# A change to a kernel

A Trainium2 kernel in raw Bass. Each change is traced through the code before it is run; then its result is given, and at the end why.

## The inputs

From the reference program:

~~~python
D_MODEL = 1024
BATCH = 1
SEQ = 512
DEPTH = 1
N_META = 16
GRID_W = 64
Q_BLOCK = 128
ROPE_THETA = 10000.0
MLA_HEADS = 4
Q_LORA = 256
KV_LORA = 128
NOPE_DIM = 128
ROPE_DIM = 64
V_DIM = 128
QK_DIM = NOPE_DIM + ROPE_DIM
GQA_HEADS = 4
GQA_KV_HEADS = 2
GQA_DIM = 128
AXIAL_HALF = GQA_DIM // 2
MLA_WIDTH = MLA_HEADS * V_DIM
GQA_WIDTH = GQA_HEADS * GQA_DIM
MIX_WIDTH = MLA_WIDTH + GQA_WIDTH
IN_SPLITS = (Q_LORA, KV_LORA, ROPE_DIM, GQA_HEADS * GQA_DIM, GQA_KV_HEADS * GQA_DIM, GQA_KV_HEADS * GQA_DIM)
IN_COLS = sum(IN_SPLITS)
IN_OFFSETS = tuple(int(o) for o in np.cumsum(IN_SPLITS)[:-1])
N_EXPERTS = 32
TOP_K = 4
D_FF = D_MODEL
SWIGLU_LIMIT = 7.0
SWIGLU_ALPHA = 1.702
RMS_EPS = 1e-6
LN_EPS = 1e-5
DEEPNORM_ALPHA = (2.0 * DEPTH) ** 0.25
DEEPNORM_BETA = (8.0 * DEPTH) ** -0.25
CHUNK = 64
N_PREV_CHUNKS = 8
BAND = (N_PREV_CHUNKS + 1) * CHUNK
HEAD_DIM = 64
H_A = 8
H_B = 4
V_DIM_B = 2 * HEAD_DIM
W_A = H_A * HEAD_DIM
QK_B = H_B * 2 * HEAD_DIM
REL_CLIP = 128
def setup_inputs(seed=0):
    out = dict(first_inputs(seed))
    for name, value in second_inputs(seed + 1).items():
        if name != "x":
            out[name + "_2"] = value
    return out
def setup_inputs(seed=0):
    import zlib
    import numpy as np
    out = dict(_drawn_inputs(seed))
    spreads = {}
    factors = {'b_router': 3.862,
     'b_gate_up': 8.0,
     'b_down': 5.836,
     'b_gate_2': 6.491,
     'rel_bias_2': 3.876,
     'lambda_q1_2': 8.0,
     'lambda_k1_2': 8.0,
     'lambda_q2_2': 64.0,
     'lambda_k2_2': 51.616,
     'subln_g_2': 5.459,
     'ln1_b_2': 2.712,
     'ln2_b_2': 2.797}
    for name, (base, spread) in spreads.items():
        noise = np.random.default_rng([zlib.crc32(name.encode()), seed]).standard_normal(out[name].shape)
        drawn = base * np.exp(spread * noise) if base else spread * noise
        out[name] = __import__('jax').numpy.asarray(drawn.astype(out[name].dtype))
    for name, factor in factors.items():
        out[name] = (out[name] * factor).astype(out[name].dtype)
    return out
~~~

## The kernel

This version passes the check below. Parts that the changes do not touch are left out, as marked.

~~~python
import math
from contextlib import ExitStack
import concourse.bass as bass
from concourse import mybir
F32 = mybir.dt.float32
I32 = mybir.dt.int32
U32 = mybir.dt.uint32
F32R = mybir.dt.float32r
ALU = mybir.AluOpType
ACT = mybir.ActivationFunctionType
AX = mybir.AxisListType
P = 128
D = 1024
KD = D // P
S = 512
NT = S // P
META = 16
# ... lines 18 to 25 left out
E, TOPK = 32, 4
T = 128
EMBED_ORDER = (4, 0, 1, 2, 3)
XTRA = (S * TOPK - E) // T
ITEMS = E + XTRA
LAST = E - 1
OVER = ITEMS + 1 - LAST
# ... lines 33 to 39 left out
SW = 4096
NW, NH = 3, 2
PIECES = 4
# ... lines 43 to 47 left out
DH = 64
# ... lines 49 to 53 left out
TWO_PI_PARTS = (6.28125, 0.0019350051879882812, 3.0199160695e-07)
CHAINS = {
# ... lines 56 to 62 stand in the diff
    "scores_psum": [("s_psum", 32), ("sa_psum", 32), ("sb_psum", 32)],
    "probs_psum": [("pT_psum", 32), ("pTa_psum", 32), ("pTb_psum", 16)],
# ... lines 65 to 73 left out
    "std_act": [("o_std", 2), ("ob_std", 1)],
    "ln_var": [("ln0_var", 5)] + [(f"ln{n}_var", 4) for n in range(1, 5)],
# ... lines 76 to 82 stand in the diff
    "inv_dve": [("inv", 32), ("inva", 16), ("b_inv", 16)],
# ... lines 84 to 92 stand in the diff
    "added": [("pos_in", 16)],
    "places_dve": [("placed", 4)],
# ... lines 95 to 108 left out
def build(nc, A, out):
    ctx = ExitStack()
    with ctx:
# ... lines 112 to 117 left out
        sem = Sems()
# ... lines 119 to 122 left out
        PS = ctx.enter_context(nc.psum_tensor("PS", [P, 8, 512], F32))
# ... lines 124 to 137 left out
        meta_i = sb("meta_i", [1, 32], I32)
        tl_i = sb("tl_i", [P, ITEMS + 1], I32)
        tl_c = sb("tl_c", [P, 1], I32)
        to_i = sb("to_i", [P, ITEMS + 1], I32)
        to_c = sb("to_c", [P, 1], I32)
        xs = sb("xs", [P, 720])
        ident, permG, permB, triu, ones = (cm[:, i, :] for i in range(5))
        EPS_LN, EPS_1, EPS_2, INV, SGN = (colc[:, i:i + 1] for i in range(5))
        TOKID1, PAD1, PMOD = colc[:, 6:10], colc[:, 10:11], colc[:, 11:12]
        def v(at, *shape, parts=P, of=act):
            n = 1
            for x in shape:
                n *= x
            a = of[0:parts, at:at + n]
            if len(shape) == 2:
                a = a.rearrange("p (a b) -> p a b", a=shape[0])
            if len(shape) == 3:
                a = a.rearrange("p (a b c) -> p a b c", a=shape[0], b=shape[1])
            return a
# ... lines 157 to 190 left out
        H1 = ring[:, 20480:24576].rearrange("p (t d) -> p t d", t=NT)
# ... lines 192 to 195 left out
        RT = 25600
# ... lines 197 to 202 left out
        gate = v(RT + 864, NT, TOPK)
        gsum = v(RT + 880, NT)
        grec = v(RT + 884, NT)
        rankp = v(RT + 888, NT * TOPK)
        slotf = v(RT + 904, NT * TOPK)
        itemf = v(RT + 920, NT * TOPK)
        cntc = v(RT + 936, 1, parts=E)
        xc = v(RT + 937, 1, parts=E)
        prec = v(RT + 938, 1, parts=E)
        xt2 = v(RT + 939, 3, parts=E)
        Fm = v(RT + 942, 32, parts=E)
        last_at = v(RT + 974, 1)
# ... lines 215 to 226 stand in the diff
        iotas = v(11776, P)
        GT = part(5120, NT, P, parts=3 * E)
        Gf3 = part(5744, NT, 3 * E)
        bd3 = part(3072, D, parts=3 * E)
        bd = v(4096, D, parts=3 * E)
# ... lines 232 to 234 left out
        yb = v(3072, D)
        aThi, aTlo = part(4096, 2, 4 * T), part(5120, 2, 4 * T)
        bias2 = part(6144, 2 * D)
        bgu = v(0, 2 * D, parts=2 * E)
        xThi, xTlo = part(8192, KD, T), part(9216, KD, T)
        xg = v(10240, D)
        selall = v(11264, ITEMS + 1)
        sel = part(11312, P)
        slot_gate = v(11440, ITEMS + 1)
# ... lines 244 to 307 left out
        def past(name, value):
            on, base = BASE.get(name, (name, 0))
            return sem[on], base + value
        def signal(name, by=1):
            given[name] = given.get(name, 0) + by
            return sem[BASE.get(name, (name, 0))[0]]
        def latest(name):
            return past(name, given[name])
        def put(name, b):
            on = signal(name)
            where[name, given[name]] = b
            return on
        def bank_of(name, n):
            return PS[:, where[name, n], :]
        @block.tensor
        def _(eng):
# ... lines 324 to 328 left out
            def mm(o, lhsT, rhs, first=True, last=True, **kw):
                return eng.matmul(o, lhsT, rhs, start=first, stop=last, **kw)
# ... lines 331 to 529 left out
            def project(g, t):
                eng.wait_ge(*past("oT_out", NT * g + t + 1))
                rows = slice(t * P, (t + 1) * P)
                for hf in range(2):
                    n, cols = 8 * g + 2 * t + hf, slice(hf * 512, (hf + 1) * 512)
# ... lines 535 to 556 left out
            def take(b, name, value):
                eng.wait_ge(*free[b])
                free[b] = past(name, value)
            def ranks(t):
                b = (5, 3, 4, 5)[t]
                take(b, "first_hot", 2 * t + 1)
                for s_ in range(t + 1):
                    if s_ == t:
                        eng.wait_ge(*past("tile_routed", 3 * t + 3))
                    ins = mm(PS[:, b, 0:E], triu if s_ == t else ones, Mm[:, s_, :], s_ == 0, s_ == t)
                ins.then_inc(put("rank_psum", b), 1)
            ranks(0)
            cur[0] = 0
            turn_tile(NT - 1)
# ... lines 571 to 595 stand in the diff
                eng.wait_ge(*past("token_hot", t + 1))
                for j in range(TOPK):
                    ins = mm(PS[:, 4, 0:2 * E], OHs[:, TOPK * t + j, :], listing[:, TOPK * t + j, :], t + j == 0,
                             t + j == NT + TOPK - 2)
            ins.then_inc(put("list_psum", 4), 1)
            def prefixes():
                eng.wait_ge(*past("extras", 1))
                take(5, "prefix_out", 2)
                mm(PS[:, 5, 0:E + 1], xc.to_broadcast([E, P]), triu[0:E, 0:E + 1])
                mm(PS[0:E, 5, 64:65], triu[0:E, 0:E], xc).then_inc(put("prefix_psum", 5), 1)
            def turn_gates():
                eng.wait_ge(*past("gates_split", 1))
                take(4, "gT_out", 1)
                for t in range(NT):
                    ins = eng.transpose(PS[0:3 * E, 4, t * P:(t + 1) * P], Gf3[:, t, :].bitcast(F32), ident)
                ins.then_inc(put("gT_psum", 4), 1)
            def extras_of():
                eng.wait_ge(*past("extra_of", 1))
# ... lines 614 to 631 stand in the diff
                                        gb[:, hh, :].rearrange("s (m j) -> s j m", j=4)[:, j, :], ident)
                ins.then_inc(sem[f"act_turned{hh}"], 1)
            eng.sem_inc(sem["down_used"], 4)
            def bf3(banks, lhs, c, kk, first, last, place=None, halves=range(2)):
                hi = W1hi[c % CS if place is None else place]
# ... lines 637 to 644 left out
            def base(n):
                t, hf = n // 2, n % 2
                if n == 0:
                    eng.wait_ge(*past("gT_out", 1))
# ... lines 649 to 651 left out
                mm(PS[:, b, :], GT[:, t, :], bd3[:, hf * 512:(hf + 1) * 512]).then_inc(put("base_psum", b), 1)
            def bias(hh, first):
                for n in range(2):
                    cols = slice((2 * hh + n) * 512, (2 * hh + n + 1) * 512)
                    ins = mm(PS[:, 2 * hh + n, :], sel, bias2[:, cols], first, not first)
                return ins
            def first_gate_up():
# ... lines 659 to 661 left out
                for c in range(8):
                    hh = c // 4
                    if c == 4:
                        eng.wait_ge(*past("bias_lo", 2))
# ... lines 666 to 670 left out
                    if c == 3:
                        eng.wait_ge(sem["sel_ready"], 1)
                        eng.wait_ge(*past("bias_lo", 1))
                        eng.wait_ge(*past("bias_padded", 1))
# ... lines 675 to 680 left out
                    if c >= 4:
                        base(2 * c - 8)
# ... lines 683 to 689 stand in the diff
                    eng.wait_ge(sem[f"lin_sat{hh}"], i)
                    eng.wait_ge(sem[f"glu_act{hh}"], i)
                    bias(hh, True)
                    for c in range(4 * hh, 4 * hh + 4):
                        eng.wait_ge(sem["low"], count_high(i, c))
                        for kk in range(2):
# ... lines 696 to 705 stand in the diff
                turn_rows()
            def turn_gated(i, hh):
# ... lines 708 to 710 left out
            def down(i):
                eng.wait_ge(sem["down_free"], i)
                for hh in range(2):
                    eng.wait_ge(sem[f"aT_low{hh}"], i)
                    for c in range(8 + 2 * hh, 10 + 2 * hh):
                        eng.wait_ge(sem["low"], count_high(i, c))
                        for kk in range(2):
                            j = 2 * (c % 2) + kk
                            ins = bf3(4, (aThi[:, hh, j * T:(j + 1) * T], aTlo[:, hh, j * T:(j + 1) * T]), c, kk,
                                      hh == 0 and j == 0, hh == 1 and j == 3)
                        ins.then_inc(sem["down_used"], 1)
                        if c == 10:
                            turn_gated(i, 0)
                turn_gated(i, 1)
            def last_gate_up(i, hh):
                eng.wait_ge(sem[f"lin_sat{hh}"], i)
                eng.wait_ge(sem[f"glu_act{hh}"], i)
                for n in range(2):
                    cols = slice((2 * hh + n) * 512, (2 * hh + n + 1) * 512)
                    mm(PS[:, 2 * hh + n, :], sel, bias2[:, cols], True, False)
                for c in range(4 * hh, 4 * hh + 4):
                    eng.wait_ge(sem["low"], count_last(i, "gate_up", c))
                    for kk in range(2):
                        k = 2 * (c % 4) + kk
                        ins = bf3(2 * hh, (xThi[:, k, :], xTlo[:, k, :]), c, kk, False, k == KD - 1,
                                  place_last("gate_up", c))
# ... lines 737 to 739 left out
                return bf3(4, (aThi[:, hh, j * T:(j + 1) * T], aTlo[:, hh, j * T:(j + 1) * T]), c, kk,
                           hh == 0 and j == 0, hh == 1 and j == 3, place_last(kind, c), **kw)
# ... lines 742 to 752 stand in the diff
            n_extra = eng.value_load(meta_i[0:1, 17:18], min_val=0, max_val=XTRA)
            with eng.Fori(0, XTRA) as o:
                with eng.If(o < n_extra):
                    gate_up(o + LAST)
                    down(o + LAST)
            final = n_extra + LAST
# ... lines 759 to 761 left out
            eng.wait_ge(sem["down_free"], final)
# ... lines 763 to 772 left out
            eng.wait_ge(sem["down_free"], final + 1)
# ... lines 774 to 873 left out
            def scores_a(q):
# ... lines 875 to 879 left out
                for e in range(2):
                    rows = slice(DH * e, DH * (e + 1))
# ... lines 882 to 1064 left out
        def _(eng):
# ... lines 1066 to 1142 left out
            n_extra = eng.value_load(meta_i[0:1, 17:18], min_val=0, max_val=XTRA)
# ... lines 1144 to 1203 left out
        def _(eng):
# ... lines 1205 to 1217 left out
            def centre(n):
                t = EMBED_ORDER[n]
                rows = P if t < NT else META
# ... lines 1221 to 1223 left out
            for n, t in enumerate(EMBED_ORDER):
                rows = P if t < NT else META
# ... lines 1226 to 1359 left out
            eng.wait_ge(*past("mix_psum", 16))
            def gate_exp(t):
                eng.wait_ge(*past("tile_routed", 3 * t + 2))
                A_(gate[:, t, :], v8[:, t, 0:TOPK], ACT.Exp, bias=grec[:, t:t + 1],
                          accum_out=gsum[:, t:t + 1]).then_inc(signal("gate_exp"), 1)
# ... lines 1365 to 1369 left out
            A_(small[:, 44:46], small[:, 42:44], ACT.Exp).then_inc(signal("lam_exp"), 1)
            eng.wait_ge(*past("logits_psum", NT))
            for t in range(NT):
                eng.wait_ge(*past("tile_routed", 3 * t + 3))
                A_(listing[:, TOPK * t:TOPK * (t + 1), 0:E], OH[:, TOPK * t:TOPK * (t + 1), :], ACT.Copy,
                   scale=TOKID1[:, t:t + 1]).then_inc(signal("token_hot"), 1)
            eng.wait_ge(*past("bias_one", 1))
            for hh in range(2):
# ... lines 1378 to 1389 stand in the diff
            def sigmoid(i, hh, again=True):
                eng.wait_ge(sem["gate_up_used"], 8 * i + (4 * hh + 4))
                if again:
                    eng.wait_ge(sem[f"glu_act{hh}"], i)
                gate_up = PS[:, 2 * hh:2 * hh + 2, :].rearrange("s b (m e) -> s b m e", e=2)
                A_(sg[:, hh, :].rearrange("s (b m) -> s b m", b=2), gate_up[:, :, :, 0], ACT.Sigmoid,
                   scale=1.702).then_inc(sem[f"sig_done{hh}"], 1)
            def act_high(i, hh):
                eng.wait_ge(sem[f"act_turned{hh}"], i)
                A_(aThi[:, hh, :], PS[:, 6 + hh, :], ACT.Copy).then_inc(sem[f"aT_high{hh}"], 1)
            def take_product(i):
                eng.wait_ge(sem["down_used"], 4 * i)
                eng.wait_ge(sem["added"], 16 * i - 16)
                A_(yb, PS[:, 4:6, :].rearrange("p a b -> p (a b)"), ACT.Copy,
                   scale=slot_gate[:, bass.ds(i - 2, 1)]).then_inc(sem["down_free"], 1)
            eng.sem_inc(sem["down_free"], 1)
            def item(i, second=False):
                if not second:
                    chunk_high(i, 0)
                chunk_high(i, 1)
                act_high(i, 0)
                chunk_high(i, 2)
                chunk_high(i, 3)
                act_high(i, 1)
                if not second:
                    take_product(i)
                for c in range(4, 8):
                    chunk_high(i, c)
                sigmoid(i, 0)
                for c in range(8, CH):
                    chunk_high(i, c)
                sigmoid(i, 1)
                rows_high(i + 1)
            eng.wait_ge(*past("prefix_psum", 1))
            A_(prefix, bank_of("prefix_psum", 1)[:, 0:E + 1], ACT.Copy).then_inc(signal("prefix_out"), 1)
            A_(prec, bank_of("prefix_psum", 1)[0:E, 64:65], ACT.Copy).then_inc(signal("prefix_out"), 1)
            chunk_high(0, 6, first=True)
            eng.wait_ge(*past("router_in", 80))
            eng.wait_ge(*past("list_psum", 1))
            A_(bd3, bd, ACT.Copy).then_inc(signal("bd_high"), 1)
            eng.wait_ge(*past("gated", 1))
# ... lines 1431 to 1440 stand in the diff
            item(1, second=True)
            with eng.Fori(2, LAST) as i:
                item(i)
            eng.wait_ge(sem["meta_ready"], 1)
            n_extra = eng.value_load(meta_i[0:1, 17:18], min_val=0, max_val=XTRA)
            with eng.Fori(0, XTRA) as o:
                with eng.If(o < n_extra):
                    item(o + LAST)
# ... lines 1449 to 1484 left out
            def split_piece(n, m):
                cols = slice(m * SW // PIECES, (m + 1) * SW // PIECES)
# ... lines 1487 to 1502 left out
            for m in range(PIECES):
                cols = slice(m * SW // PIECES, (m + 1) * SW // PIECES)
# ... lines 1505 to 1645 left out
            for t in range(NT):
                ln_std(4, t + 1, t)
                for hf in range(2):
                    cols = slice(hf * 512, (hf + 1) * 512)
# ... lines 1650 to 1653 left out
        def _(eng):
            ts, tt, stt = eng.tensor_scalar, eng.tensor_tensor, eng.scalar_tensor_tensor
# ... lines 1656 to 1690 left out
            def centring(n):
                t = EMBED_ORDER[n]
                rows = P if t < NT else META
# ... lines 1694 to 1729 left out
            def square(j):
                xs, _, need = job(j)
# ... lines 1732 to 1734 left out
                for m, x in enumerate(xs):
                    w = x.shape[1]
                    tok = tt(sqb[:, j % 2, m * S:m * S + w], x, x, ALU.mult)
                    if m == len(xs) - 1:
                        tok.then_inc(signal("squared"), 1)
            def scale(j):
                xs, gs, _ = job(j)
# ... lines 1742 to 1807 left out
            def take_heads(g, t):
                n, rows = NT * g + t + 1, slice(t * P, (t + 1) * P)
# ... lines 1810 to 1898 left out
            def first_hot(t):
                eng.wait_ge(*past("rank_psum", t + 1))
                eng.tensor_copy(R2[:, t, :], bank_of("rank_psum", t + 1)[:, 0:E]).then_inc(
                    signal("first_hot"), 1)
# ... lines 1903 to 1920 left out
            eng.tensor_reduce(rankp, picked, AX.X, ALU.add).then_inc(signal("dve_step"), 1)
# ... lines 1922 to 1931 left out
            def base(n):
# ... lines 1933 to 1935 left out
                stt(x, x, ALPHA, bank_of("base_psum", n + 1), ALU.mult, ALU.add).then_inc(signal("based"), 1)
            def swiglu(i, hh, again=True):
                eng.wait_ge(sem[f"sig_done{hh}"], i + 1)
                gate_up = PS[:, 2 * hh:2 * hh + 2, :].rearrange("s b (m e) -> s b m e", e=2)
# ... lines 1940 to 1947 left out
                stt(gb[:, hh, :], gb[:, hh, :], GLU_TOP, lb[:, hh, :], ALU.min, ALU.mult).then_inc(
                    sem[f"a_ready{hh}"], 1)
            def act_low(i, hh):
                eng.wait_ge(sem[f"aT_high{hh}"], i)
                tt(aTlo[:, hh, :], PS[:, 6 + hh, :], aThi[:, hh, :].bitcast(F32), ALU.subtract).then_inc(
                    sem[f"aT_low{hh}"], 1)
            def list_items():
                listed = bank_of("list_psum", 1)
                ts(pad, listed[:, 0:LAST], 0.0, PAD1, ALU.is_equal, ALU.mult).then_inc(signal("dve_step"), 1)
                eng.wait_ge(*latest("dve_step"))
# ... lines 1958 to 1964 stand in the diff
                ts(meta_i[0:1, 1:18], of[0:1, 0:17], float(LAST), None, ALU.min).then_inc(signal("over_named"), 1)
                ts(selall[:, LAST:ITEMS], of[:, 0:XTRA + 1], float(LAST), PMOD, ALU.min, ALU.is_equal).then_inc(
# ... lines 1967 to 1989 stand in the diff
                chunk_low(i, 2)
                chunk_low(i, 3)
                act_low(i, 1)
                for c in range(4, 8):
                    chunk_low(i, c)
# ... lines 1995 to 2002 stand in the diff
                chunk_low(0, c)
            swiglu(0, 0, again=False)
# ... lines 2005 to 2010 left out
            eng.wait_ge(*past("lam_exp", 1))
            tt(lamn, small[:, 45:46], small[:, 44:45], ALU.subtract).then_inc(signal("dve_step"), 1)
# ... lines 2013 to 2016 left out
            base(6)
# ... lines 2018 to 2025 stand in the diff
            with eng.Fori(0, XTRA) as o:
                with eng.If(o < n_extra):
                    item(o + LAST)
            final = n_extra + LAST
            def last_low(kind, c):
                eng.wait_ge(sem["high"], count_last(final, kind, c))
                tt(W1lo[c], W1[c], W1hi[place_last(kind, c)].bitcast(F32), ALU.subtract).then_inc(sem["low"], 1)
# ... lines 2033 to 2048 left out
            eng.tensor_copy(place_of, tl_c[:, :]).then_inc(signal("dve_step"), 1)
# ... lines 2050 to 2057 left out
            def split_piece(n, m):
                cols = slice(m * SW // PIECES, (m + 1) * SW // PIECES)
# ... lines 2060 to 2069 left out
            def low_product(n):
                eng.wait_ge(*past("y_hi", n + 1))
                cols = slice(n * 512, (n + 1) * 512)
# ... lines 2073 to 2104 left out
                eng.tensor_reduce(small[:, 32:34], e, AX.X, ALU.max).then_inc(signal("dve_step"), 1)
# ... lines 2106 to 2171 left out
            def heads_low(g, tiles=range(NT)):
                for t in tiles:
                    rows = o2_rows(t, g)
# ... lines 2175 to 2251 left out
        def _(eng):
# ... lines 2253 to 2303 left out
            eng.tensor_copy(maskb, hank.bitcast(I32)).then_inc(signal("pool_step"), 1)
# ... lines 2305 to 2318 left out
            eng.iota(iotas, [[1, P]], base=0, channel_multiplier=0, allow_small_or_imprecise_dtypes=True).then_inc(
                signal("iotas_in"), 1)
            eng.wait_ge(*latest("iotas_in"))
            eng.wait_ge(*past("sines", 2))
# ... lines 2323 to 2328 left out
            ts(selall[:, 0:LAST], iotas[:, 0:LAST], PMOD, None, ALU.is_equal).then_inc(signal("sel_made"), 1)
            eng.wait_ge(*latest("sel_made"))
            eng.tensor_copy(sel, selall[:, 0:1].to_broadcast([P, P])).then_inc(sem["sel_ready"], 1)
            eng.wait_ge(*past("bias_in", 32))
            up = bgu.rearrange("e (m t) -> e m t", t=2)[:, :, 1]
            ts(up, up, 1.0, None, ALU.add).then_inc(signal("bias_one"), 1)
            eng.wait_ge(*latest("bias_one"))
# ... lines 2336 to 2348 stand in the diff
            eng.wait_ge(*latest("pool_step"))
            tt(xc, xt2[:, 0:1], xt2[:, 1:2], ALU.add).then_inc(signal("pool_step"), 1)
            eng.wait_ge(*latest("pool_step"))
            tt(xc, xc, xt2[:, 2:3], ALU.add).then_inc(signal("extras"), 1)
            for t in range(NT):
                eng.wait_ge(*past(f"h1_{t}_out", 16))
            eng.wait_ge(*past("tokens_listed", 1))
            def gather(n):
                eng.sem_inc(sem["pool_passed"], 1)
                eng.tensor_copy(tl_c[:, :], tl_i[:, bass.ds(n, 1)]).then_inc(sem["rows_named"], 1)
                eng.wait_ge(sem["rows_named"], n)
                eng.sem_inc(sem["pool_passed"], 1)
# ... lines 2361 to 2366 stand in the diff
                    sem["sel_ready"], 1)
# ... lines 2368 to 2372 left out
            def count_past():
                eng.wait_ge(*past("prefix_out", 2))
                eng.tensor_copy(Fm[:, 16:17], xc).then_inc(signal("pool_step"), 1)
                tt(prec, prec, xc, ALU.add).then_inc(signal("pool_step"), 1)
                eng.wait_ge(*latest("pool_step"))
                ts(Fm[:, 0:16], iotas[0:E, 0:16], prec, None, ALU.is_ge).then_inc(signal("extra_of"), 1)
                ts(first_item, prefix[:, 0:E], float(LAST), None, ALU.add).then_inc(signal("pool_step"), 1)
                ts(last_at, prefix[:, E:E + 1], float(LAST), None, ALU.add).then_inc(signal("pool_step"), 1)
                eng.wait_ge(*latest("pool_step"))
                ts(first_item[:, LAST:E], first_item[:, LAST:E], last_at, -1.0, ALU.subtract, ALU.add).then_inc(
                    signal("pool_step"), 1)
                ts(beyond, R2, float(T), None, ALU.is_ge).then_inc(signal("pool_step"), 1)
                ts(more_past, R2, float(2 * T), None, ALU.is_ge).then_inc(signal("pool_step"), 1)
                eng.wait_ge(*latest("pool_step"))
                tt(tiles_past, beyond, more_past, ALU.add).then_inc(signal("pool_step"), 1)
# ... lines 2388 to 2390 left out
                tt(tiles_past, tiles_past, more_past, ALU.add).then_inc(signal("pool_step"), 1)
                tt(beyond, beyond, across(first_item), ALU.mult).then_inc(signal("pool_step"), 1)
                eng.wait_ge(*latest("pool_step"))
                tt(beyond, beyond, tiles_past, ALU.add).then_inc(signal("pool_step"), 1)
                ts(more_past, tiles_past, -float(T), None, ALU.mult).then_inc(signal("pool_step"), 1)
                eng.wait_ge(*latest("pool_step"))
                tt(more_past, more_past, R2, ALU.add).then_inc(signal("pool_step"), 1)
                ts(beyond[:, :, 0:LAST], beyond[:, :, 0:LAST], -1.0, None, ALU.add).then_inc(signal("pool_step"), 1)
                ts(beyond[:, :, LAST:E], beyond[:, :, LAST:E], last_at, None, ALU.add).then_inc(signal("pool_step"), 1)
                eng.wait_ge(*latest("pool_step"))
            def pick(x, to):
                for t in range(NT):
                    chosen = slice(TOPK * t, TOPK * (t + 1))
                    tt(picked[:, chosen, :], OH[:, chosen, :], x[:, t:t + 1, :].to_broadcast([P, TOPK, E]),
                       ALU.mult).then_inc(signal("pool_step"), 1)
                eng.wait_ge(*latest("pool_step"))
                n = E // 2
                while n > 1:
                    tt(picked[:, :, 0:n], picked[:, :, 0:n], picked[:, :, n:2 * n], ALU.add).then_inc(
                        signal("pool_step"), 1)
                    eng.wait_ge(*latest("pool_step"))
                    n //= 2
                tt(to.rearrange("p (k o) -> p k o", o=1), picked[:, :, 0:1], picked[:, :, 1:2], ALU.add).then_inc(
# ... lines 2414 to 2442 stand in the diff
                eng.tensor_copy(to_c[:, :], to_i[:, bass.ds(i - 2, 1)]).then_inc(sem["places_named"], 1)
                eng.wait_ge(sem["places_named"], i - 1)
# ... lines 2445 to 2453 stand in the diff
            def item(i):
                next_rows(i)
# ... lines 2456 to 2474 stand in the diff
            with eng.Fori(0, XTRA) as o:
                with eng.If(o < n_extra):
                    item(o + LAST)
            final = n_extra + LAST
            add_product(final)
            eng.wait_ge(sem["rows_in"], 16 * final)
            eng.sem_inc(sem["pool_passed"], 1)
            eng.tensor_copy(tl_c[:, :], to_i[:, bass.ds(final, 1)]).then_inc(sem["last_named"], 1)
            add_product(final + 1)
# ... lines 2484 to 2524 left out
def constants():
# ... lines 2526 to 2538 left out
    cols = np.zeros((P, 16), f)
# ... lines 2540 to 2542 left out
    cols[rot, 3] = inv[d[rot] % 8]
    cols[rot, 4] = np.where(d[rot] < 8, -1.0, 1.0)
# ... lines 2545 to 2583 left out
~~~

## The check

Each version is built for the chip and then run in the instruction-level simulator with its race detector on. The run must end, and the outputs must be finite and agree with the reference within bounds. A version can fail by a data race, a semaphore race, a deadlock, NaN or inf, wrong values, a read of memory that it has not written, or a refusal by the build. The simulator fills memory that was never written with NaN and refuses most reads of bytes that still belong to an earlier tile.

## Change 1, to the kernel above

~~~diff
--- before.py
+++ after.py
@@ -56,7 +56,7 @@
     "turned_psum": [("hT_psum", 9), ("oT_psum", 8), ("h1T_psum", 8), ("x2T_psum", 8), ("o2T_psum", 8),
                     ("x3T_psum", 8)],
     "product_psum": [("z_psum", 14), ("vg_psum", 5), ("qr_psum", 4), ("qn_psum", 4), ("kn_psum", 8), ("v_psum", 5),
-                     ("mix_psum", 16), ("rank_psum", 4), ("count_psum", 1), ("list_psum", 1),
+                     ("mix_psum", 16), ("rank_psum", 4), ("rows_psum", 2), ("count_psum", 1), ("list_psum", 1),
                      ("prefix_psum", 1), ("gT_psum", 1), ("base_psum", 8), ("extra_psum", 1), ("over_psum", 4), ("va2_psum", 4), ("qa2_psum", 4),
                      ("ka2_psum", 4), ("qb2_psum", 4), ("kb2_psum", 4), ("vb2_psum", 4),
                      ("mix2_psum", 8), ("ff2_psum", 16)],
@@ -76,7 +76,7 @@
     "ln_std": [("ln0_std", 5)] + [(f"ln{n}_std", 4) for n in range(1, 5)],
     "ln_out": [("ln0_out", 4)] + [(f"ln{n}_out", 4) for n in (1, 2, 3)] + [("ln4_out", 8)],
     "ln_gb": [(f"ln{n}_gb", 32) for n in range(5)],
-    "misc_act": [("sines", 2), ("gate_exp", 4), ("lam_exp", 1), ("count_out", 1), ("prefix_out", 2), ("gT_out", 1)],
+    "misc_act": [("sines", 2), ("gate_exp", 4), ("lam_exp", 1), ("rows_out", 2), ("count_out", 1), ("prefix_out", 2), ("gT_out", 1)],
     "partner_dve": [("rope_sin", 14), ("rope2_sin", 8)],
     "max_dve": [("max", 32), ("maxa", 16), ("maxb", 16)],
     "probs_dve": [("pT_out", 64), ("pTa_out", 16), ("pTb_out", 16)],
@@ -84,9 +84,9 @@
     "turned_gains": [("oT_out", 8), ("o2T_lo", 8)],
     "residual_dve": [("mix", 16), ("y_lo", 2), ("summed", 8), ("mix2", 8), ("ff_out", 16)],
     "routing_dve": [("lam_dot", 2), ("tile_routed", 3 * 4), ("based", 8)],
-    "lists_dve": [("first_hot", 8), ("list_hot", 8), ("tokens_listed", 1), ("places_listed", 1), ("gates_listed", 1),
-                  ("over_named", 3), ("over_listed", 3)],
-    "routing_pool": [("sel_made", 1), ("bias_one", 1), ("bias_padded", 1), ("bias_lo", 2), ("extras", 1), ("gated", 1),
+    "lists_dve": [("first_hot", 8), ("list_hot", 8), ("bias_lo", 2), ("gated", 1), ("tokens_listed", 1), ("places_listed", 1),
+                  ("gates_listed", 1), ("over_named", 3), ("over_halved", 1), ("over_summed", 1), ("over_listed", 3)],
+    "routing_pool": [("sel_made", 1), ("bias_one", 1), ("bias_padded", 1), ("extras", 1),
                      ("gates_split", 1), ("bd_low", 1), ("extra_of", 1), ("over_made", 4)],
     "lists_act": [("token_hot", 4), ("bias_hi", 2), ("bd_high", 1), ("gates_high", 2)],
     "biased_dve": [("sa_biased", 16), ("sb_masked", 16)],
@@ -215,12 +215,13 @@
         prefix = v(RT + 976, E + 1)
         R2 = v(11936, NT, E)
         Gf = v(12064, NT, E)
-        over_tok = v(11936, TOPK, 2 * OVER)
+        over_tok = [v(11936 + m * TOPK * 2 * OVER, TOPK, 2 * OVER) for m in range(2)]
         beyond, tiles_past, more_past = xs[:, 512:640].rearrange("p (t e) -> p t e", t=NT), v(RT + 512, NT, E), v(RT + 640, NT, E)
         picked = xs[:, 0:512].rearrange("p (k e) -> p k e", e=E)
         first_item = xs[:, 640:640 + E]
         pad, pad_over = xs[:, 672:672 + LAST], xs[:, 672 + LAST:672 + LAST + OVER]
-        over_hot = xs[:, 0:512].rearrange("p (k s) -> p k s", k=TOPK)
+        over_hot = [x.rearrange("p (k s) -> p k s", k=TOPK) for x in (xs[:, 0:512], v(RT, TOPK * P))]
+        over_half, over_sum = xs[:, 512:512 + 2 * OVER], xs[:, 512 + 2 * OVER:512 + 4 * OVER]
         OH0 = v(R0, NT, P)
         OHs = v(2048, NT * TOPK, P)
         listing = v(5120, NT * TOPK, 2 * E)
@@ -571,25 +572,30 @@
             ranks(1)
             router(NT - 1)
             ranks(2)
-            def first_rows(t):
-                eng.wait_ge(*past("first_hot", 2 * t + 2))
-                rows = H1[:, t, :].rearrange("s (p k) -> s k p", k=KD)
+            def first_rows(hf):
+                take(hf, "rows_out", hf + 1)
+                for t in range(NT):
+                    if hf == 0:
+                        eng.wait_ge(*past("first_hot", 2 * t + 2))
+                    ins = mm(PS[:, hf, :], OH0[:, t, :], H1[:, t, hf * 512:(hf + 1) * 512], t == 0, t == NT - 1)
+                    if hf == 0 and t == 0:
+                        ranks(3)
+                ins.then_inc(put("rows_psum", hf), 1)
+            def turn_rows():
                 for k in range(KD):
-                    b = 6 + k // 4
-                    if t == 0 and k % 4 == 0:
-                        eng.wait_ge(*free[b])
-                    ins = mm(PS[:, b, k % 4 * P:(k % 4 + 1) * P], rows[:, k, :], OH0[:, t, :], t == 0 and k % 4 == 0,
-                             t == NT - 1 and k % 4 == 3, skip_group_check=True)
-                return ins
+                    ins = eng.transpose(PS[:, 6 + k // 4, k % 4 * P:(k % 4 + 1) * P],
+                                        xg.rearrange("s (p k) -> s k p", k=KD)[:, k, :], ident)
+                ins.then_inc(sem["rows_turned"], 1)
             first_rows(0)
             first_rows(1)
-            ranks(3)
-            first_rows(2)
-            first_rows(3).then_inc(sem["rows_turned"], 1)
             take(3, "count_out", 1)
             for t in range(NT):
                 ins = mm(PS[0:E, 3, 0:1], Mm[:, t, :], ones[:, 0:1], t == 0, t == NT - 1)
             ins.then_inc(put("count_psum", 3), 1)
+            for b in (6, 7):
+                eng.wait_ge(*free[b])
+            eng.wait_ge(*past("rows_out", 2))
+            turn_rows()
             take(4, "gates_listed", 1)
             for t in range(NT):
                 eng.wait_ge(*past("list_hot", 2 * t + 2))
@@ -614,18 +620,11 @@
                 take(5, "over_named", 3)
                 mm(PS[:, 5, 0:XTRA + 2], ones[0:E, :], Fm[:, 0:XTRA + 2]).then_inc(put("extra_psum", 5), 1)
             def list_over(t):
-                if t == 0:
-                    take(4, "over_listed", 3)
                 eng.wait_ge(*past("over_made", t + 1))
                 for j in range(TOPK):
-                    ins = mm(PS[:, 4, 0:2 * OVER], over_hot[:, j, :], over_tok[:, j, :], t + j == 0,
-                             t + j == NT + TOPK - 2)
+                    ins = mm(PS[:, 4, 0:2 * OVER], over_hot[t % 2][:, j, :], over_tok[t % 2][:, j, :],
+                             t % 2 + j == 0, t % 2 + j == TOPK)
                 ins.then_inc(put("over_psum", 4), 1)
-            def turn_rows():
-                for k in range(KD):
-                    ins = eng.transpose(PS[:, 6 + k // 4, k % 4 * P:(k % 4 + 1) * P],
-                                        xg.rearrange("s (p k) -> s k p", k=KD)[:, k, :], ident)
-                ins.then_inc(sem["rows_turned"], 1)
             def turn_act(hh):
                 for j in range(4):
                     ins = eng.transpose(PS[:, 6 + hh, j * P:(j + 1) * P],
@@ -683,7 +682,7 @@
                         base(2 * c - 7)
                 eng.wait_ge(sem["rows_in"], 16)
                 turn_rows()
-            def gate_up(i, over=False):
+            def gate_up(i):
                 eng.wait_ge(sem["xT_low"], i + 1)
                 eng.wait_ge(sem["sel_ready"], i + 1)
                 for hh in range(2):
@@ -696,10 +695,12 @@
                             k = 2 * (c % 4) + kk
                             ins = bf3(2 * hh, (xThi[:, k, :], xTlo[:, k, :]), c, kk, False, k == KD - 1)
                         ins.then_inc(sem["gate_up_used"], 1)
-                        if over and c == 0:
+                        if isinstance(i, int) and i == 1 and c == 0:
                             extras_of()
-                        if over and c % 2 == 0:
-                            list_over(c // 2)
+                        if isinstance(i, int) and i > 1 and c == 6:
+                            eng.wait_ge(sem["down_free"], i)
+                            list_over(2 * i - 4)
+                            list_over(2 * i - 3)
                 eng.wait_ge(sem["rows_in"], 16 * i + 16)
                 eng.wait_ge(sem["aT_low0"], i)
                 eng.wait_ge(sem["aT_low1"], i)
@@ -742,11 +743,17 @@
             first_gate_up()
             turn_gated(0, 0)
             turn_gated(0, 1)
-            gate_up(1, over=True)
+            gate_up(1)
             for b in (4, 5):
                 eng.wait_ge(*free[b])
             down(1)
-            with eng.Fori(2, LAST) as i:
+            gate_up(2)
+            eng.wait_ge(*past("over_halved", 1))
+            down(2)
+            gate_up(3)
+            eng.wait_ge(*past("over_summed", 1))
+            down(3)
+            with eng.Fori(4, LAST) as i:
                 gate_up(i)
                 down(i)
             eng.wait_ge(sem["meta_ready"], 1)
@@ -1378,12 +1385,16 @@
                 cols = slice(hh * D, (hh + 1) * D)
                 A_(bias2[0:2 * E, cols], bgu[:, cols], ACT.Copy).then_inc(signal("bias_hi"), 1)
             chunk_high(0, 3, first=True)
-            eng.wait_ge(*past("count_psum", 1))
-            A_(cntc, bank_of("count_psum", 1)[0:E, 0:1], ACT.Copy).then_inc(signal("count_out"), 1)
+            for hf in range(2):
+                eng.wait_ge(*past("rows_psum", hf + 1))
+                A_(xg[:, hf * 512:(hf + 1) * 512], bank_of("rows_psum", hf + 1), ACT.Copy).then_inc(
+                    signal("rows_out"), 1)
             def rows_high(n):
                 eng.wait_ge(sem["rows_turned"], n + 1)
                 A_(xThi.rearrange("p k s -> p (k s)"), PS[:, 6:8, :].rearrange("p a b -> p (a b)"),
                    ACT.Copy).then_inc(sem["xT_high"], 1)
+            eng.wait_ge(*past("count_psum", 1))
+            A_(cntc, bank_of("count_psum", 1)[0:E, 0:1], ACT.Copy).then_inc(signal("count_out"), 1)
             rows_high(0)
             for c in range(4, CS):
                 chunk_high(0, c, first=True)
@@ -1431,10 +1442,10 @@
             for m in (0, 2):
                 A_(Gf3[:, :, m * E:(m + 1) * E], Gf, ACT.Copy).then_inc(signal("gates_high"), 1)
             chunk_high(0, 7, first=True)
+            sigmoid(0, 0, again=False)
             eng.wait_ge(*past("gT_psum", 1))
             A_(GT.rearrange("p a b -> p (a b)"), bank_of("gT_psum", 1)[0:3 * E, :], ACT.Copy).then_inc(
                 signal("gT_out"), 1)
-            sigmoid(0, 0, again=False)
             chunk_high(1, 0)
             sigmoid(0, 1, again=False)
             rows_high(1)
@@ -1958,7 +1969,7 @@
                 stt(to_i[:, 0:LAST], listed[:, 0:LAST], -1.0, pad, ALU.add, ALU.add).then_inc(
                     signal("places_listed"), 1)
                 eng.tensor_copy(slot_gate[:, 0:LAST], listed[:, E:E + LAST]).then_inc(signal("gates_listed"), 1)
-            def list_over():
+            def name_over():
                 eng.wait_ge(*past("extra_psum", 1))
                 of = bank_of("extra_psum", 1)
                 eng.tensor_copy(meta_i[0:1, 0:1], iotas[0:1, LAST - 1:LAST]).then_inc(signal("over_named"), 1)
@@ -1967,23 +1978,39 @@
                     signal("over_named"), 1)
                 eng.wait_ge(*latest("over_named"))
                 eng.sem_inc(sem["meta_ready"], 1)
+            def halve_over():
+                eng.wait_ge(*past("over_psum", 2))
+                eng.tensor_copy(over_half, bank_of("over_psum", 2)[:, 0:2 * OVER]).then_inc(signal("over_halved"), 1)
+            def list_over():
+                cols = slice(LAST, ITEMS + 1)
                 eng.wait_ge(*past("over_psum", NT))
-                listed, cols = bank_of("over_psum", NT), slice(LAST, ITEMS + 1)
-                ts(tl_i[:, cols], listed[:, 0:OVER], -1.0, 0.0, ALU.add, ALU.max).then_inc(signal("over_listed"), 1)
-                ts(pad_over, listed[:, 0:OVER], 0.0, PAD1, ALU.is_equal, ALU.mult).then_inc(signal("dve_step"), 1)
+                tt(over_sum, bank_of("over_psum", NT)[:, 0:2 * OVER], over_half, ALU.add).then_inc(
+                    signal("over_summed"), 1)
+                eng.wait_ge(*latest("over_summed"))
+                ts(tl_i[:, cols], over_sum[:, 0:OVER], -1.0, 0.0, ALU.add, ALU.max).then_inc(signal("over_listed"), 1)
+                ts(pad_over, over_sum[:, 0:OVER], 0.0, PAD1, ALU.is_equal, ALU.mult).then_inc(signal("dve_step"), 1)
                 eng.wait_ge(*latest("dve_step"))
-                stt(to_i[:, cols], listed[:, 0:OVER], -1.0, pad_over, ALU.add, ALU.add).then_inc(
+                stt(to_i[:, cols], over_sum[:, 0:OVER], -1.0, pad_over, ALU.add, ALU.add).then_inc(
                     signal("over_listed"), 1)
-                eng.tensor_copy(slot_gate[:, cols], listed[:, OVER:2 * OVER]).then_inc(signal("over_listed"), 1)
+                eng.tensor_copy(slot_gate[:, cols], over_sum[:, OVER:2 * OVER]).then_inc(signal("over_listed"), 1)
+            for hh in range(2):
+                cols = slice(hh * D, (hh + 1) * D)
+                eng.wait_ge(*past("bias_hi", hh + 1))
+                eng.wait_ge(*past("bias_one", 1))
+                tt(bias2[0:E, cols], bgu[0:E, cols], bias2[0:E, cols].bitcast(F32), ALU.subtract).then_inc(
+                    signal("bias_lo"), 1)
             rows_low(0)
+            eng.wait_ge(*past("list_hot", 2 * NT))
+            eng.tensor_reduce(Gf, listing.rearrange("p (t k) c -> p t k c", k=TOPK)[:, :, :, E:2 * E].rearrange(
+                "p t k e -> p t e k"), AX.X, ALU.add).then_inc(signal("gated"), 1)
             eng.wait_ge(*past("list_psum", 1))
             ts(tl_i[:, 0:LAST], bank_of("list_psum", 1)[:, 0:LAST], -1.0, 0.0, ALU.add, ALU.max).then_inc(
                 signal("tokens_listed"), 1)
             for c in range(1, 4):
                 chunk_low(0, c)
             list_items()
-            def item(i, second=False):
-                if not second:
+            def item(i, then=None):
+                if then is not name_over:
                     chunk_low(i, 0)
                 chunk_low(i, 1)
                 act_low(i, 0)
@@ -1995,8 +2022,8 @@
                 swiglu(i, 0)
                 for c in range(8, CH):
                     chunk_low(i, c)
-                if second:
-                    list_over()
+                if then:
+                    then()
                 swiglu(i, 1)
                 rows_low(i + 1)
             for c in range(4, 6):
@@ -2018,8 +2045,10 @@
             base(7)
             swiglu(0, 1, again=False)
             rows_low(1)
-            item(1, second=True)
-            with eng.Fori(2, LAST) as i:
+            item(1, name_over)
+            item(2, halve_over)
+            item(3, list_over)
+            with eng.Fori(4, LAST) as i:
                 item(i)
             eng.wait_ge(sem["meta_ready"], 1)
             n_extra = eng.value_load(meta_i[0:1, 17:18], min_val=0, max_val=XTRA)
@@ -2336,13 +2365,6 @@
             eng.wait_ge(*past("logits_psum", NT))
             eng.wait_ge(*past("first_hot", 2 * NT))
             eng.memset(bias2[2 * E:P, :].bitcast(F32), 0.0).then_inc(signal("bias_padded"), 1)
-            for hh in range(2):
-                cols = slice(hh * D, (hh + 1) * D)
-                eng.wait_ge(*past("bias_hi", hh + 1))
-                if hh == 0:
-                    eng.wait_ge(*latest("bias_padded"))
-                tt(bias2[0:E, cols], bgu[0:E, cols], bias2[0:E, cols].bitcast(F32), ALU.subtract).then_inc(
-                    signal("bias_lo"), 1)
             eng.wait_ge(*past("count_out", 1))
             for m in range(3):
                 ts(xt2[:, m:m + 1], cntc, float(T * (m + 1)), None, ALU.is_gt).then_inc(signal("pool_step"), 1)
@@ -2361,6 +2383,9 @@
                 eng.indirect_dma_start(out=xg, out_offset=None, in_=h1_d,
                                        in_offset=bass.IndirectOffsetOnAxis(ap=tl_c[:, 0:1], axis=0)
                                        ).then_inc(sem["rows_in"], 16)
+            def next_rows(i):
+                eng.wait_ge(sem["rows_turned"], i + 1)
+                gather(i + 1)
             def select(n):
                 eng.sem_inc(sem["pool_passed"], 1)
                 eng.tensor_copy(sel, selall[:, bass.ds(n, 1)].to_broadcast([P, P])).then_inc(
@@ -2414,29 +2439,24 @@
                     signal("pool_step"), 1)
                 eng.wait_ge(*latest("pool_step"))
             def over_table(t):
-                if t:
-                    eng.wait_ge(*past("over_psum", t))
+                if t > 1:
+                    eng.wait_ge(*past("over_psum", t - 1))
+                hot, tok = over_hot[t % 2], over_tok[t % 2]
                 for k in range(TOPK):
                     n = TOPK * t + k
-                    ts(over_hot[:, k, :], iotas, slotf[:, n:n + 1], None, ALU.is_equal).then_inc(signal("pool_step"), 1)
-                    ts(over_tok[:, k, 0:OVER], iotas[:, LAST:ITEMS + 1], itemf[:, n:n + 1], TOKID1[:, t:t + 1],
+                    ts(hot[:, k, :], iotas, slotf[:, n:n + 1], None, ALU.is_equal).then_inc(signal("pool_step"), 1)
+                    ts(tok[:, k, 0:OVER], iotas[:, LAST:ITEMS + 1], itemf[:, n:n + 1], TOKID1[:, t:t + 1],
                        ALU.is_equal, ALU.mult).then_inc(signal("pool_step"), 1)
-                    ins = ts(over_tok[:, k, OVER:], iotas[:, LAST:ITEMS + 1], itemf[:, n:n + 1], gate[:, t, k:k + 1],
+                    ins = ts(tok[:, k, OVER:], iotas[:, LAST:ITEMS + 1], itemf[:, n:n + 1], gate[:, t, k:k + 1],
                              ALU.is_equal, ALU.mult)
                     ins.then_inc(*((signal("pool_step"), 1) if k < TOPK - 1 else (signal("over_made"), 1)))
-            gather(1)
-            by_pick = listing.rearrange("p (t k) c -> p t k c", k=TOPK)[:, :, :, E:2 * E]
-            eng.wait_ge(*past("list_hot", 2 * NT))
-            tt(Gf, by_pick[:, :, 0, :], by_pick[:, :, 1, :], ALU.add).then_inc(signal("pool_step"), 1)
-            for k in (2, 3):
-                eng.wait_ge(*latest("pool_step"))
-                tt(Gf, Gf, by_pick[:, :, k, :], ALU.add).then_inc(signal("pool_step" if k == 2 else "gated"), 1)
+            next_rows(0)
+            eng.wait_ge(*past("gated", 1))
             eng.wait_ge(*past("gates_high", 2))
             tt(Gf3[:, :, E:2 * E], Gf, Gf3[:, :, 0:E].bitcast(F32), ALU.subtract).then_inc(signal("gates_split"), 1)
             eng.wait_ge(*past("bd_high", 1))
             tt(bd3[0:E, :], bd[0:E, :], bd3[0:E, :].bitcast(F32), ALU.subtract).then_inc(signal("bd_low"), 1)
             count_past()
-            pick(beyond, itemf)
             def add_product(i):
                 eng.wait_ge(sem["down_free"], i)
                 eng.sem_inc(sem["pool_passed"], 1)
@@ -2445,9 +2465,6 @@
                 eng.sem_inc(sem["pool_passed"], 1)
                 eng.indirect_dma_start(out=acc_d, out_offset=bass.IndirectOffsetOnAxis(ap=to_c[:, 0:1], axis=0),
                                        in_=yb, in_offset=None, compute_op=ALU.add).then_inc(sem["added"], 16)
-            def next_rows(i):
-                eng.wait_ge(sem["rows_turned"], i + 1)
-                gather(i + 1)
             def next_select(i):
                 eng.wait_ge(sem["gate_up_used"], 8 * i + 5)
                 select(i + 1)
@@ -2456,19 +2473,35 @@
                 add_product(i)
                 next_select(i)
             next_select(0)
-            pick(more_past, slotf)
-            over_table(0)
+            next_rows(1)
             for t in range(NT):
                 eng.wait_ge(*past("based", 2 * t + 2))
                 eng.dma_start(acc_d[t * P:(t + 1) * P, :], H1[:, t, :]).then_inc(signal("sums_begun", 16), 16)
             eng.dma_start(acc_d[S:S + T, :], H1[:, 0, :]).then_inc(signal("sums_begun", 16), 16)
-            next_rows(1)
-            for t in range(1, NT):
-                over_table(t)
+            pick(beyond, itemf)
             next_select(1)
+            pick(more_past, slotf)
+            over_table(0)
             eng.wait_ge(*past("places_listed", 1))
+            eng.wait_ge(*past("sums_begun", 80))
+            next_rows(2)
+            add_product(2)
+            over_table(1)
+            next_select(2)
+            over_table(2)
+            next_rows(3)
+            add_product(3)
+            over_table(3)
             eng.wait_ge(*past("over_listed", 3))
-            eng.wait_ge(*past("sums_begun", 80))
+            next_select(3)
+            with eng.Fori(4, LAST) as i:
+                item(i)
+            n_extra = eng.value_load(meta_i[0:1, 17:18], min_val=0, max_val=XTRA)
+            with eng.Fori(0, XTRA) as o:
+                with eng.If(o < n_extra):
+                    item(o + LAST)
+            final = n_extra + LAST
+            add_product(final)
             with eng.Fori(2, LAST) as i:
                 item(i)
             n_extra = eng.value_load(meta_i[0:1, 17:18], min_val=0, max_val=XTRA)
~~~

### Trace

1. The diff, in order.
- Chains: `rows_psum` 2 and `rows_out` 2 added; `bias_lo` and `gated` moved from the Pool chain to `lists_dve`; `over_halved` and `over_summed` added.
- Views: `over_tok` and `over_hot` become pairs; `over_half` and `over_sum` are new in `xs`.
- PE start: `first_rows` writes banks 0 and 1; `turn_rows` then transposes `xg` into banks 6 and 7.
- PE: `list_over` is split over items 2 and 3 in bank 4; items 1 to 3 are unrolled and the loop starts at 4.
- ACT: evacuates `rows_psum` into `xg`; `count_out` comes after it; first `sigmoid` comes earlier.
- DVE: `name_over`, `halve_over`, `list_over`; takes over `bias_lo` and `gated`; loop from 4.
- Pool: loses `bias_lo` and the `Gf` sum; `next_rows` moved up; tail reordered, with items 2 and 3 by hand and a new loop.

2. Does each chain keep program order? PE puts `rank_psum` 4 inside `first_rows(0)` (`ranks(3)` at t = 0) before `ins.then_inc(put("rows_psum", hf), 1)`, then count. ACT signals `rows_out` twice, then `count_out`. DVE issues `bias_lo`, `gated`, `tokens_listed`, the two list signals, `over_named` 3, halved, summed, listed 3. All match the tables.

3. Who writes `xg` before the first `turn_rows`? ACT copies both halves and signals `rows_out` 2; PE waits `past("rows_out", 2)`. `next_rows(0)` waits `rows_turned` 1 before gather(1) overwrites `xg`. That closes it.

4. Do the over buffers fit? XTRA = 2016 // 128 = 15, ITEMS = 47, OVER = 47 + 1 - 31 = 17. `over_half` and `over_sum` are `xs[512:546]` and `xs[546:580]`, inside old `beyond` (512:640). `pick(beyond, itemf)` reads that on Pool before `over_made` 1, PE waits on it, and DVE waits on `over_psum` 2. `over_tok` is 2 × 136 elements from 11936, ending at 12208, over R2 and Gf. R2 is last read in `count_past` on Pool; `Gf` is read by ACT, followed by `gates_high` 2, which Pool awaits. Any owner of the last 16 elements, and of `v(RT, 512)`, is not in the printed lines.

5. Can bank 4 collide? In `gate_up(2)` at c = 6 PE waits `down_free` ≥ 2, so `take_product(2)` has read banks 4 and 5. `list_over(0)` and `(1)` form one group: start where `t % 2 + j == 0`, stop where the sum is 4. DVE copies it under `over_psum` 2 and PE waits `over_halved` before `down(2)`. For t = 2, 3 the same holds with `down_free` 3 and `over_summed`. Ordered.

6. Can items 2 and 3 deadlock? Pool `next_rows(2)` needs `rows_turned` 3, given at the end of `gate_up(1)`. `add_product(2)` needs `down_free` 2, from ACT after `down(1)`. `over_table(1)` then feeds PE's c = 6. `next_select(2)` needs `gate_up_used` 21, reached at c = 4 of item 2, before c = 6. `over_table(2)` needs `over_psum` 1. `next_rows(3)` needs `rows_turned` 4, at the end of `gate_up(2)`, whose `rows_in` 48 comes from gather(3). `add_product(3)` needs `down_free` 3, and `over_table(3)` releases `list_over(3)`. No cycle appears.

7. What does Pool run after `next_select(3)`? The added lines are `with eng.Fori(4, LAST) as i: item(i)`, `n_extra = ...`, the `Fori(0, XTRA)` loop, `final = n_extra + LAST`, `add_product(final)`. Directly after them the context lines remain: `with eng.Fori(2, LAST) as i: item(i)`, `n_extra = eng.value_load(...)`, and the unchanged listing goes on with another XTRA loop, `final`, `add_product(final)`. Are the second ones the old ones deleted elsewhere? The hunk counts (19 old, 35 new) keep them as context, so Pool walks items 2 to 30, and the extras, a second time. The other four engines make one pass.

8. Second pass, i = 2. `next_rows(2)` waits `rows_turned` ≥ 3, long met. gather(3) does `eng.tensor_copy(tl_c[:, :], tl_i[:, bass.ds(n, 1)]).then_inc(sem["rows_named"], 1)`, then `eng.wait_ge(sem["rows_named"], n)` with n = 3. With n_extra = 0 the first pass already left `rows_named` at 31 (gathers 1 to 31), so the wait passes before this copy completes. The indirect DMA then reads `tl_c` with nothing ordering it behind the copy. The Trainium skill's GPSIMD page says consecutive Pool instructions are no barrier, and a wait on the producer's completion semaphore is required; this one no longer waits for that producer.

9. The same holds for the rest. `eng.wait_ge(sem["places_named"], i - 1)` asks for 1 with `places_named` already at about 30, so `to_c` is read unordered by the accumulate DMA. `add_product(2)` waits `down_free` ≥ 2, already met, and reads `yb`, while ACT may write the last product into `yb` once `added` reaches the earlier count. `next_select(2)` waits `gate_up_used` ≥ 21, already met, and rewrites `sel` while PE's `last_gate_up` may be reading it as the stationary operand of the `bias2` matmuls. For i = 16 gather(17) waits for 17, for i = 30 gather(31) waits for 31, each with the count well above it.

10. Is the second pass hung before it races? Every wait in it asks for a value the first pass has passed, so it goes straight through. It would also accumulate whatever stands in `yb` into the `acc_d` rows of the old items, giving wrong sums, and add extra counts to `added`, on which ACT's `take_product` waits. Those follow from the same loop but come after the first unordered `tl_c` access.

11. Weighing: the reordered prologue and the split over lists hold up in the printed lines. The repeated Pool loop is reached on every schedule. Its first gather reads `tl_c` against an unfinished copy, followed by `to_c`, `yb` and `sel`. The race detector is expected to stop there; wrong values or a semaphore race over `added` are the lesser possibilities.

Verdict before the run: it fails with a data race (chance of passing: 3 in 100).

### Result

The version failed with a data race.

~~~text
RaceCondition: Single-core race (core 0)
READ(tl_c) without proper synchronization with prior op WRITE(tl_c) which is Pool instruction #323, but this READ is only synchronized with Pool instructions through #321.
Prior Instruction I-11904 :  PL TensorCopy out=[dt.int32@tl_c_set:[[1, 128], [1, 1]]] in=[dt.int32@tl_i_set:R[Pool_tmp_11907][[48, 128], [1, 1]]]  update:S[rows_named]++1
Current Instruction I-11913 :  PL DMACopy out=[dt.float32@act_set+10240:[[26624, 128], [1, 1024]]] in=[dt.float32@h1_d_set:[[1024, 512], [1, 1024]], dt.int32@tl_c_set:[[1, 128], [1, 1]], R[Pool_last_index_11911]] queue=qPoolDynamic mode=Copy oob_is_err=True cce_op=AluOpType.bypass single_packet=False ant_dge_precooked=False  update:S[rows_in]+=16
~~~

## Trying a fix

Step 7 names the fault: the duplicated Pool loop. The message's Pool TensorCopy I-11904 (#323) writes `tl_c` in `gather`; DMACopy I-11913 reads it, synchronized only through #321, because `rows_named` is already high, as step 8 says. Only one walk may remain, starting at item 4.

~~~diff
--- before.py
+++ after.py
@@ -2503,12 +2503,4 @@
             final = n_extra + LAST
             add_product(final)
-            with eng.Fori(2, LAST) as i:
-                item(i)
-            n_extra = eng.value_load(meta_i[0:1, 17:18], min_val=0, max_val=XTRA)
-            with eng.Fori(0, XTRA) as o:
-                with eng.If(o < n_extra):
-                    item(o + LAST)
-            final = n_extra + LAST
-            add_product(final)
             eng.wait_ge(sem["rows_in"], 16 * final)
             eng.sem_inc(sem["pool_passed"], 1)
~~~

Pool then runs items 2 and 3 by hand, 4 to 30 in one loop, the extras once and `add_product(final)` once, so each `rows_named` and `places_named` wait again asks for its newest copy. The patch adds no buffer or count. The remaining risk is a fault hidden behind this one: the owners of `v(RT, TOPK * P)` and the end of `over_tok` are not printed, and the reordered prologue has not yet passed a complete run. Chance of passing: 83 in 100.

The patched version passed the check.

The run confirms that the second Pool walk was the fault and that no other fault stood behind it in the simulator; the patched version was not run on a chip. The patch cures it: one loop from item 4, one extras loop and one `add_product(final)` remain. It gives up no part of the change and no overlap. Cutting the first copy and raising the kept loop's start from 2 to 4 would leave the same code.

## Why change 1 failed

A wait for at least n orders a reader behind a copy only while the increments ahead of that copy leave the count below n. The rule comes from the code, by setting each wait's value against its count, and the run with a single walk bears it out.

Before the change Pool walked the items once, so the wait in `gather` and the one before the accumulate DMA each asked for the copy just issued.

A chip could be harmed. By the code, the repeated `add_product` calls would accumulate `yb` into `acc_d` again (not run).

The trace in hindsight. Steps 7 and 8 decided it and hold: step 7 read the old loop as context after the new one, and step 8 turned that into counts. These recount as the trace has them: OVER 17, `over_tok` ending at 12208, `gate_up_used` 21 at c = 4 of item 2, and `places_named` 30 after the first `add_product(final)` with no extras. Step 7's "other four engines make one pass" is printed only for PE, ACT and DVE; the rest is left out. Step 4's owner of the last 16 elements and of `v(RT, 512)` rests on unprinted lines; the patched version's pass shows no fault there in the simulator. The `places_named`, `yb`, `sel` and `added` faults of steps 9 and 10 share the second pass, which the patched version lacks.

To carry over. When a hunk adds an unrolled prologue and a new loop, read the context lines after it for the old loop still standing, and compare each cumulative wait's value with the count reached before that loop starts.
